# A change to a kernel

A Trainium2 kernel in raw Bass. Each change is traced through the code before it is run; then its result is given, and at the end why.

## The inputs

From the reference program:

~~~python
D_MODEL = 1024
BATCH = 1
SEQ = 512
DEPTH = 2
HEAD_DIM = 64
MLA_HEADS = 8
MLA_NOPE = 64
MLA_ROPE = 32
MLA_V = 64
MLA_Q_LORA = 384
MLA_KV_LORA = 256
ROPE_THETA = 10000.0
SWA_HEADS = 8
SWA_KV_HEADS = 2
SWA_WINDOW = 128
REL_BUCKETS = 32
REL_MAX_DIST = 128
FOX_HEADS = 16
D_FF = 4 * D_MODEL
D_PLE = 256
BLOCK_Q = 128
DN_ALPHA = (2 * DEPTH) ** 0.25
DN_BETA = (8 * DEPTH) ** -0.25
NORM_EPS = 1e-5
NEG_INF = -1e30
N_EVEN = (DEPTH + 1) // 2
N_ODD = DEPTH // 2
EVEN_SPLIT = (MLA_Q_LORA, MLA_KV_LORA, MLA_ROPE, SWA_HEADS * HEAD_DIM,
              SWA_KV_HEADS * HEAD_DIM, SWA_KV_HEADS * HEAD_DIM)
EVEN_IN = MLA_Q_LORA + MLA_KV_LORA + MLA_ROPE + (SWA_HEADS + 2 * SWA_KV_HEADS) * HEAD_DIM
EVEN_MIX = MLA_HEADS * MLA_V + SWA_HEADS * HEAD_DIM
ODD_SPLIT = (FOX_HEADS * HEAD_DIM, FOX_HEADS * HEAD_DIM, FOX_HEADS * HEAD_DIM, FOX_HEADS)
ODD_IN = 3 * FOX_HEADS * HEAD_DIM + FOX_HEADS
ODD_MIX = FOX_HEADS * HEAD_DIM
DEPTH_2 = 1
CHUNK = 64
HEAD_SIZE = 64
def setup_inputs(seed=0):
    out = dict(first_inputs(seed))
    for name, value in second_inputs(seed + 1).items():
        if name != "x":
            out[name + "_2"] = value
    return out
def setup_inputs(seed=0):
    import zlib
    import numpy as np
    out = dict(_drawn_inputs(seed))
    spreads = {}
    factors = {'rel_bias': 2.815,
     'ev_q_norm': 8.0,
     'ev_kv_norm': 8.0,
     'ev_sinks': 60.774,
     'ple_b_gate': 8.0,
     'b_gate_2': 3.838,
     'aaa_a0_2': 4.518,
     'k_k_2': 41.613,
     'k_a_2': 4.059,
     'ln_x_g_2': 4.556,
     'ln_x_b_2': 8.0,
     'conv_b_2': 5.172,
     'conv_ln_g_2': 3.585,
     'conv_ln_b_2': 8.0,
     'norm_ff_g_2': 3.524}
    for name, (base, spread) in spreads.items():
        noise = np.random.default_rng([zlib.crc32(name.encode()), seed]).standard_normal(out[name].shape)
        drawn = base * np.exp(spread * noise) if base else spread * noise
        out[name] = __import__('jax').numpy.asarray(drawn.astype(out[name].dtype))
    for name, factor in factors.items():
        out[name] = (out[name] * factor).astype(out[name].dtype)
    return out
~~~

## The kernel

This version passes the check below. Parts that the changes do not touch are left out, as marked.

~~~python
from contextlib import ExitStack
import numpy as np
import concourse.bass as bass
from concourse import mybir
F32 = mybir.dt.float32
F32R = mybir.dt.float32r
ALU = mybir.AluOpType
ACT = mybir.ActivationFunctionType
AX = mybir.AxisListType.X
P = 128
T = 512
D = 1024
NC = D // P
NB = T // P
SLOTS = 4
ALPHA = 4 ** 0.25
# ... lines 17 to 20 left out
class Idx:
    def __init__(self, turn, k):
        self.turn, self.k = turn, k
    def __add__(self, n):
        return Idx(self.turn, self.k + n)
    @property
    def v(self):
        return self.turn * 4 + self.k
    def over4(self):
        return self.turn + self.k // 4
    def over2(self):
        return self.turn * 2 + self.k // 2
class Walk:
    def __init__(self):
        self.p = 0
        self.g = 0
        self.mid = 0
        self.od = 0
        self.op = 0
        self.h = 0
        self.norm = 0
        self.nsq = 0
        self.u = 0
# ... lines 44 to 49 stand in the diff
        full -= 1
    if full >= 2:
        with eng.Fori(0, full) as t:
            for k in range(4):
                body(Idx(t, k))
    else:
        full = 0
    for j in range(4 * full, n):
        body(Idx(0, j))
# ... lines 59 to 61 left out
for _n, _c in (("q_norm", 3), ("kv_norm", 2), ("ln1_g", 16), ("ln1_b", 16), ("ln2_g", 16), ("ln2_b", 16),
# ... lines 63 to 70 left out
class Chain:
    def __init__(self, eng, sem):
        self.eng, self.sem, self.n, self.turn, self.per = eng, sem, 0, 0, 0
    def link(self, ins):
        self.n += 1
        ins.then_inc(self.sem, 1)
        self.eng.wait_ge(self.sem, self.turn * self.per + self.n)
# ... lines 78 to 95 left out
def build(nc, A, n_panels, b2_start):
    ctx = ExitStack()
    with ctx:
        def sb(name, shape, dt=F32, at=ctx):
            return at.enter_context(nc.sbuf_tensor("sb_" + name, shape, dt))
        def sem(name):
            return ctx.enter_context(nc.semaphore(name))
        raw = sb("raw", [P, SLOTS, D])
        wh = sb("wh", [P, SLOTS, D], F32R)
        wl = sb("wl", [P, SLOTS, D], F32R)
        x = sb("x", [P, NC, T])
        bh = [sb(f"bh{i}", [P, NC, T], F32R) for i in range(2)]
        bl = [sb(f"bl{i}", [P, NC, T], F32R) for i in range(2)]
        par = sb("par", [P, NPAR])
        ident = sb("ident", [P, P])
        ones = sb("ones", [P, P])
        mask = sb("mask", [P, P])
        t2 = sb("t2", [P, 2, T])
        sq = sb("sq", [P, 2, T])
        eps = sb("eps", [P, 4])
        w4 = sb("w4", [P, 4 * T])
        s1, s1c, sd, rs = (w4[:, i * T:(i + 1) * T] for i in range(4))
        psum = ctx.enter_context(nc.psum_tensor("banks", [P, 8, T], F32))
        def pcol(name, c=0):
            o = PAR[name][0]
            if isinstance(c, Idx):
                c = c.v
            return par[:, o + c:o + c + 1] if isinstance(c, int) else par[:, bass.ds(c + o, 1)]
# ... lines 124 to 126 left out
            pj = sb("pj", [P, NC, T], F32, part)
# ... lines 128 to 147 left out
                bias = sb("bias", [P, 8, 2 * P], F32, swa)
# ... lines 149 to 189 left out
        hi_ready, lo_ready = sem("hi_ready"), sem("lo_ready")
        panel_done, mid_done = sem("panel_done"), sem("mid_done")
        bank_free = [sem("bank0_free"), sem("bank1_free")]
        opnd_dve, opnd_pool = sem("opnd_dve"), sem("opnd_pool")
# ... lines 194 to 198 left out
        s1_ready, mu_done, d_ready, sq_ready, sq_used = (sem(n) for n in (
            "s1_ready", "mu_done", "d_ready", "sq_ready", "sq_used"))
        sd_ready, t_ready, nhi_ready = sem("sd_ready"), sem("t_ready"), sem("nhi_ready")
        pp_in, ph_ready, pl_ready, xn_ready, xnh_ready = (sem(n) for n in (
            "pp_in", "ph_ready", "pl_ready", "xn_ready", "xnh_ready"))
        s_ready, nm_ready, exp_done, rc_done, p_ready, pt_ready, pt_copied, o_ready, ohi_done = (sem(n) for n in (
            "s_ready", "nm_ready", "exp_done", "rc_done", "p_ready", "pt_ready", "pt_copied", "o_ready", "ohi_done"))
        qk_staged, v_staged, lat_sq, lat_ss, lat_sd, lat_t, lat_h, lat_l = (sem(n) for n in (
            "qk_staged", "v_staged", "lat_sq", "lat_ss", "lat_sd", "lat_t", "lat_h", "lat_l"))
        snk_ready, snk_done, brow_ps, brow_out, bias_in, fox_a, fox_b, const_set = (sem(n) for n in (
            "snk_ready", "snk_done", "brow_ps", "brow_out", "bias_in", "fox_a", "fox_b", "const_set"))
        brow_mm, fsel_in, qs_zero = sem("brow_mm"), sem("fsel_in"), sem("qs_zero")
        scaled, wk_in, wk_set, lora_h, lora_l, m_done, mrg_h, cw_in, yz, ysg = (sem(n) for n in (
            "scaled", "wk_in", "wk_set", "lora_h", "lora_l", "m_done", "mrg_h", "cw_in", "yz", "ysg"))
        lora_z, lora_t = sem("lora_z"), sem("lora_t")
        pair_pe, pair_act, pair_dve = sem("pair_pe"), sem("pair_act"), sem("pair_dve")
# ... lines 215 to 220 stand in the diff
        def span(kind, i):
            if kind == "swa":
                return (0, P, 0) if i == 0 else (P + 2 * P * (i - 1), 2 * P, i - 1)
            return P * (i * (i + 1) // 2), P * (i + 1), 0
        @block.sync
        def _(sp):
            for s in range(SLOTS):
                sp.dma_start(raw[:, s, :], A["w"][s]).then_inc(panel_in[s], 16)
                sp.dma_start(x[:, 2 * s:2 * s + 2, :], A["xT"][:, 2 * s:2 * s + 2, :]).then_inc(x_in[s], 16)
                if s == 0:
                    sp.dma_start(par[:, :], A["par"]).then_inc(par_in, 16)
                    sp.dma_start(ident[:, :], A["ident"]).then_inc(par_in, 16)
                    sp.dma_start(mask[:, :], A["mask"]).then_inc(par_in, 16)
            def load(q):
                s = q.k % SLOTS
                sp.wait_ge(lo_ready, (q + -3).v)
# ... lines 237 to 248 left out
        M_W, M_MM, M_P, M_TA, M_TW, M_X, M_Z, M_N = M_A, M_DG, M_R, M_B, M_K, M_BD, M_KD, M_AK
# ... lines 250 to 276 left out
        def bank(product):
# ... lines 278 to 312 left out
        def _(act):
            w = Walk()
            def split(q, forced=False):
                if isinstance(q.turn, int) and (q.v >= n_pan or (q.v == B2 + 2 and not forced)):
                    return
                s = q.k % SLOTS
                act.wait_ge(panel_in[s], q.over4() * 16 + 16)
                if q.k >= SLOTS:
                    act.wait_ge(panel_done, (q + -3).v)
                nc.scalar.copy(wh[:, s, :], raw[:, s, :]).then_inc(hi_ready, 1)
            def panels(n, body):
                p0, g0 = w.p, w.g
                def step(j):
                    split(j + (p0 + 3))
                    body(j, j + p0, (g0 + j.k) % 2)
                turns(act, n, step, w.p + n in (n_pan, B2))
                w.p += n
                w.g += n
            def up():
                u0 = w.u
                def body(j, p, b):
                    act.wait_ge(panel_done, (p + 1).v)
                    act.wait_ge(u_free, (j + (u0 + 1)).v)
                    nc.scalar.activation(sq[:, j.k % 2, :], psum[:, b, :], ACT.Relu).then_inc(bank_free[b], 1)
                panels(NC, body)
                w.u += NC
            def only_split(n):
                panels(n, lambda j, p, b: None)
            def squares(src, mean, chunks):
                for c in chunks:
                    n = w.nsq
                    if mean:
# ... lines 345 to 347 left out
                        act.wait_ge(sq_used, n - 1)
                    nc.scalar.activation(sq[:, c % 2, :], src[:, c, :], ACT.Square).then_inc(sq_ready, 1)
                    w.nsq += 1
            def root(mean):
# ... lines 352 to 357 stand in the diff
                squares(src, mean, range(NC))
                root(mean)
                if final:
# ... lines 361 to 393 stand in the diff
                    nc.scalar.activation(sq[:, 0, :], psum[:, b, :], ACT.Sigmoid,
                                         bias=pcol("ple_b", j + NC * layer)).then_inc(bank_free[b], 1)
                    act.wait_ge(xn_ready, (j + (x0 + 1)).v)
                    nc.scalar.copy(bh[1][:, j.v, :], x[:, j.v, :]).then_inc(xnh_ready, 1)
                panels(NC, body)
                w.ple += 1
            def attention(kind, units, chunk0):
                h0, g0 = w.h, w.g
                def exps(u, e, between=lambda: None):
                    n = u * 2 + (h0 + e)
                    for i in range(NB):
# ... lines 405 to 408 left out
                        nc.scalar.activation(pa[:, e, col:col + width], psum[:, 4 + i, 0:width], ACT.Exp,
                                             bias=nm[:, e, i:i + 1], accum_out=sm[:, e, i:i + 1]).then_inc(exp_done, 1)
# ... lines 411 to 422 left out
                def stage(u, e):
# ... lines 424 to 429 left out
                    last = nc.scalar.copy(qs[own, slot], qa[own, u, :])
                    if kind == "fox":
                        nc.scalar.copy(ks[own, slot], ka[own, u, :])
                        for a, dst in ((0, qs), (1, ks)):
                            k = u + (8 * a + (h0 - 16) // 2)
                            col = slice(k, k + 1) if isinstance(k, int) else bass.ds(k, 1)
                            last = nc.scalar.activation(dst[other, slot], fc[other, :], ACT.Identity,
                                                        scale=fsel[other, col], bias=fsel[other, 16 + a:17 + a])
                    last.then_inc(qk_staged, 1)
                def body(u):
# ... lines 440 to 533 left out
            act.dma_start(bias[:, :, :], bass.AP(scratch, P - 1, [[SWA_F - 1, P], [P * SWA_F, 8], [1, 2 * P]])).then_inc(bias_in, 16)
            for i in range(6):
                split(Idx(0, w.p + 3))
                b = w.g % 2
                if i == 0:
                    act.wait_ge(panel_done, w.p + 1)
                    nc.scalar.copy(ka[:, 0, :], psum[:, b, :]).then_inc(bank_free[b], 1)
                elif i == 1:
                    token_major(vs[:, :, :], b, w.p + 1)
                else:
                    act.wait_ge(panel_done, w.p + 1)
                    nc.scalar.activation(qa[:, i - 2, :], psum[:, b, :], ACT.Copy, scale=HEAD_SCALE).then_inc(bank_free[b], 1)
# ... lines 546 to 560 stand in the diff
            b = w.g % 2
            act.wait_ge(fsel_in, 32)
            act.wait_ge(panel_done, w.p + 1)
            nc.scalar.activation(ft[:, 0, :], psum[:, b, :], ACT.Identity, bias=fsel[:, 18:19]).then_inc(bank_free[b], 1)
# ... lines 565 to 569 left out
            nc.scalar.activation(ft[:, 2, :], ft[:, 1, :], ACT.Exp, scale=-1.0).then_inc(act_step, 1)
            act.wait_ge(act_step, 2)
            nc.scalar.activation(ft[:, 1, :], ft[:, 2, :], ACT.Ln, bias=1.0).then_inc(fox_a, 1)
            for grp in range(GROUPS):
                p0, g0 = w.p, w.g
                def queries(j, p, b):
                    act.wait_ge(panel_done, (p + 1).v)
                    nc.scalar.activation(qa[:, j.v, :], psum[:, b, :], ACT.Copy, scale=HEAD_SCALE).then_inc(bank_free[b], 1)
                act.wait_ge(qk_staged, 16 + 8 * grp)
                panels(4, queries)
                only_split(4)
                act.wait_ge(v_staged, 8 + 8 * grp)
                for i in range(2):
                    split(Idx(0, w.p + 3))
                    split(Idx(0, w.p + 4))
                    act.wait_ge(panel_done, w.p + 2)
                    for t in range(2):
                        b = w.g % 2
                        nc.scalar.copy(va[:, 2 * t:2 * t + 2, 2 * P * i:2 * P * (i + 1)],
                                       psum[:, b, :].rearrange("p (a n) -> p a n", a=2)).then_inc(bank_free[b], 1)
# ... lines 590 to 596 stand in the diff
            act.dma_start(wm[:, :, :], A["wm"]).then_inc(wk_in, 16)
            act.dma_start(o64[:, :], A["o64"]).then_inc(wk_in, 16)
            norm(x, False, ((xn_ready, 16),))
            act.wait_ge(scaled, 1)
            split(Idx(0, B2 + 2), forced=True)
            act.wait_ge(scaled, 2)
            for i, dst in enumerate((la, rn, zr, zv)):
                split(Idx(0, w.p + 3))
                b = w.g % 2
                act.wait_ge(panel_done, w.p + 1)
                if i >= 2:
                    act.wait_ge(wk_set, 1)
                nc.scalar.copy(dst, psum[:, b, :]).then_inc(bank_free[b], 1)
# ... lines 610 to 621 left out
            def pair(c):
                p0, g0, m0 = w.p, w.g, w.mid
# ... lines 624 to 697 left out
            g0 = w.g
            def sigmoid(j, p, b):
                if j.k % 2 == 0:
                    act.wait_ge(panel_done, (p + 1).v)
                    act.wait_ge(bank_free[1 - b], (j + (g0 - 3)).over2() + 1)
                    nc.scalar.activation(sq[:, j.k // 2, :], psum[:, b, :], ACT.Sigmoid,
                                         bias=pcol("b_gate", j.over4()) if j.k else 0.0).then_inc(bank_free[b], 1)
# ... lines 705 to 725 left out
            for part_name in MLP:
                if part_name[0] == "U":
                    up()
                else:
                    only_split(NC)
            norm(x, False, ((bank_free[w.g % 2], w.g // 2), (bank_free[1 - w.g % 2], (w.g + 1) // 2)), final=True)
        @block.vector
        def _(dve):
            w = Walk()
            chain = Chain(dve, dve_step)
            link = chain.link
            def panels(n, body, links=0):
                p0, g0 = w.p, w.g
                chain.turns(n, lambda j: body(j, j + p0, (g0 + j.k) % 2, j + g0), links)
                w.p += n
                w.g += n
# ... lines 742 to 758 stand in the diff
                    dve.wait_ge(bank_free[b], g.over2() + 1)
                    h = sq[:, j.k % 2, :]
                    nc.vector.tensor_tensor(bh[hb][:, j.v, :], h, h, ALU.mult)
                    nc.vector.tensor_tensor(t2[:, j.k % 2, :], h, h, ALU.mult).then_inc(u_free, 1)
                    dve.wait_ge(u_free, (j + (u0 + 3)).v)
                    nc.vector.tensor_tensor(bl[hb][:, j.v, :], t2[:, j.k % 2, :], bh[hb][:, j.v, :].bitcast(F32),
                                            ALU.subtract).then_inc(opnd_dve, 1)
# ... lines 766 to 771 stand in the diff
                for c in range(NC):
                    nc.vector.tensor_tensor(src[:, c, :], src[:, c, :], psum[:, 2, :], ALU.subtract).then_inc(d_ready, 1)
                dve.wait_ge(sd_ready, w.norm + 1)
                link(nc.vector.reciprocal(rs, sd))
                for c in range(NC):
                    nc.vector.scalar_tensor_tensor(src[:, c, :], src[:, c, :], pcol(*gcol(c)), rs,
                                                   ALU.mult, ALU.mult).then_inc(t_ready, 1)
                w.norm += 1
                w.mean += 1
                w.op += NC
            def rms_norm(gain, final=False):
                dve.wait_ge(sd_ready, w.norm + 1)
                link(nc.vector.reciprocal(rs, sd))
                for c in range(NC):
                    dst = x[:, c, :] if final else t2[:, c % 2, :]
                    if c >= 2 and not final:
                        dve.wait_ge(opnd_pool, w.op + c - 1)
# ... lines 789 to 797 stand in the diff
                def body(j, p, b, g):
                    dve.wait_ge(bank_free[b], g.over2() + 1)
                    link(nc.vector.tensor_tensor(t2[:, 0, :], sq[:, 0, :], pj[:, j.v, :], ALU.mult))
                    nc.vector.tensor_tensor(x[:, j.v, :], x[:, j.v, :], t2[:, 0, :], ALU.add).then_inc(xn_ready, 1)
                    dve.wait_ge(xnh_ready, (j + (x0 + 1)).v)
                    nc.vector.tensor_tensor(bl[1][:, j.v, :], x[:, j.v, :], bh[1][:, j.v, :].bitcast(F32),
                                            ALU.subtract).then_inc(opnd_dve, 1)
                panels(NC, body, links=1)
                w.ple += 1
                w.od += NC
            def attention(kind, units, chunk0):
                h0, g0 = w.h, w.g
# ... lines 810 to 880 left out
            def rotate(dst, b, scale):
# ... lines 882 to 884 left out
                for d in dst:
                    last = nc.vector.tensor_tensor(d, rt[64:96, 0, :], rt[64:96, 1, :], ALU.add)
# ... lines 887 to 933 left out
            link(nc.vector.reciprocal(s1, s1c))
            for c in range(5):
                col = pcol("kv_norm", c) if c < 2 else pcol("q_norm", c - 2)
                nc.vector.scalar_tensor_tensor(lat[:, c, :], lat[:, c, :], col, rs if c < 2 else s1,
                                               ALU.mult, ALU.mult).then_inc(lat_t, 1)
            for c in range(5):
                dve.wait_ge(lat_h, c + 1)
                nc.vector.tensor_tensor(latl[:, c, :], lat[:, c, :], lath[:, c, :].bitcast(F32), ALU.subtract).then_inc(lat_l, 1)
# ... lines 942 to 944 left out
            dve.wait_ge(brow_mm, 1)
            dve.wait_ge(bias_in, 64)
            nc.vector.tensor_scalar(nsink[:, :], sink[:, :], -1.0, None, ALU.mult)
# ... lines 948 to 963 stand in the diff
            dve.wait_ge(fsel_in, 32)
            link(nc.vector.memset(fone, 1.0))
            dve.wait_ge(fox_a, 1)
            link(nc.vector.scalar_tensor_tensor(ft[:, 2, :], ft[:, 0, :], 0.0, ft[:, 1, :], ALU.min, ALU.subtract))
            nc.vector.tensor_tensor_scan(fc[:, :], fone, ft[:, 2, :], 0.0, ALU.mult, ALU.add).then_inc(fox_b, 1)
            for grp in range(GROUPS):
                skip(4)
                dve.wait_ge(qk_staged, 16 + 8 * grp)
                def keys(j, p, b, g):
                    dve.wait_ge(panel_done, (p + 1).v)
                    nc.vector.tensor_copy(ka[:, j.v, :], psum[:, b, :]).then_inc(bank_free[b], 1)
# ... lines 975 to 981 stand in the diff
            for q, gains in ((B2 + 2, (0, 1)), (B2 + 3, (2, 2))):
                s = q % SLOTS
                dve.wait_ge(panel_in[s], q // SLOTS * 16 + 16)
                for k in range(NC):
                    if gains[0] == gains[1]:
                        c = slice(k * P, k * P + P)
                        last = nc.vector.tensor_scalar(raw[:, s, c], raw[:, s, c], pcol("mu_lora", gains[0] * NC + k),
                                                       None, ALU.mult)
                        continue
                    for e in range(2):
                        c = slice(k * P + 64 * e, k * P + 64 * e + 64)
                        last = nc.vector.tensor_scalar(raw[:, s, c], raw[:, s, c], pcol("mu_lora", gains[e] * NC + k),
                                                       None, ALU.mult)
                last.then_inc(scaled, 1)
# ... lines 996 to 1020 left out
            V = nc.vector
            def pair(c):
                g0 = w.g
# ... lines 1024 to 1057 left out
                st.did(pair_dve, "ready", V.scalar_tensor_tensor(sq[:, 1, :], psum[:, 7, :], 64.0, zv, ALU.mult, ALU.mult))
# ... lines 1059 to 1135 left out
            p0, g0 = w.p, w.g
            def branches(c):
# ... lines 1138 to 1143 left out
                def taps(some):
                    for tap in some:
                        dst = t2[:, 0, :] if tap % 2 else y[:, c, :]
                        if tap == 1:
                            ins = V.tensor_scalar(dst, ub[:, tap:tap + T], cw[:, c, tap:tap + 1], None, ALU.mult)
                        else:
                            ins = V.scalar_tensor_tensor(dst, ub[:, tap:tap + T], cw[:, c, tap:tap + 1], dst, ALU.mult, ALU.add)
# ... lines 1151 to 1170 left out
            norm(lambda c: ("cln_g", c), y)
            for c in range(NC):
                dve.wait_ge(ysg, c + 1)
                V.tensor_tensor(y[:, c, :], y[:, c, :], sq[:, c % 2, :], ALU.mult).then_inc(yz, 1)
            def merged(j, p, b, g):
                slot = j.k % 2
                dve.wait_ge(panel_done, (p + 1).v)
                V.tensor_tensor(t2[:, slot, :], psum[:, b, :], sg[:, j.v, :], ALU.mult).then_inc(bank_free[b], 1)
                dve.wait_ge(bank_free[b], g.over2() + 1)
                V.tensor_tensor(mg[:, j.v, :], mg[:, j.v, :], t2[:, slot, :], ALU.add).then_inc(m_done, 1)
                dve.wait_ge(mrg_h, (j + 1).v)
# ... lines 1182 to 1194 stand in the diff
            w = Walk()
            def low(q, forced=False):
                if isinstance(q.turn, int) and (q.v >= n_pan or (q.v == B2 + 2 and not forced)):
                    return
                s = q.k % SLOTS
                pool.wait_ge(hi_ready, (q + 1).v)
                nc.gpsimd.tensor_tensor(wl[:, s, :], raw[:, s, :], wh[:, s, :].bitcast(F32), ALU.subtract).then_inc(lo_ready, 1)
            def panels(n):
                p0 = w.p
                turns(pool, n, lambda j: low(j + (p0 + 3)), w.p + n in (n_pan, B2))
                w.p += n
            def norm(bo, src=x, between=lambda c: None):
                for c in range(NC):
                    between(c)
                    pool.wait_ge(nhi_ready, NC * w.norm + c + 1)
                    y_c = t2[:, c % 2, :] if src is t2 else src[:, c, :]
                    nc.gpsimd.tensor_tensor(bl[bo][:, c, :], y_c, bh[bo][:, c, :].bitcast(F32),
                                            ALU.subtract).then_inc(opnd_pool, 1)
                w.norm += 1
                w.op += NC
            def attention(kind, units):
                h0, q0, v0 = w.h, w.qs, w.vs
# ... lines 1217 to 1234 left out
                def scale(u, e):
# ... lines 1236 to 1241 left out
                def body(u):
# ... lines 1243 to 1280 left out
            panels(6)
            w.g += 6
            attention("swa", 4)
            panels(NC)
# ... lines 1285 to 1294 stand in the diff
            pool.dma_start(fsel[:, 0:18], A["fsel"]).then_inc(fsel_in, 16)
            pool.dma_start(fsel[:, 18:19], A["bf"]).then_inc(fsel_in, 16)
            panels(1)
            w.g += 1
# ... lines 1299 to 1306 left out
            norm(0, t2)
            low(Idx(0, B2 + 2), forced=True)
# ... lines 1309 to 1332 left out
            p0 = w.p
# ... lines 1334 to 1342 left out
            norm(1, y, between)
            panels(NC)
            panels(NC)
            norm(0, t2)
            panels(8 * NC)
        @block.tensor
        def _(pe):
            w = Walk()
            def three(out, hi_a, lo_a, hi_b, lo_b, first, last):
                nc.tensor.matmul(out, hi_a, hi_b, start=first, stop=False)
                nc.tensor.matmul(out, hi_a, lo_b, start=False, stop=False)
                return nc.tensor.matmul(out, lo_a, hi_b, start=False, stop=last)
# ... lines 1355 to 1360 stand in the diff
                    p, b = j + p0, (g0 + j.k) % 2
                    s = p.k % SLOTS
                    pe.wait_ge(lo_ready, (p + 1).v)
                    bank_wait(b, j + g0)
                    for k in range(NC):
                        if ready:
                            pe.wait_ge(ready[0], ready[1] + k + 1)
                        c = slice(k * P, k * P + P)
                        last = three(psum[:, b, :], wh[:, s, c], wl[:, s, c], bh[bo][:, k, :], bl[bo][:, k, :],
                                     k == 0, k == NC - 1)
                    last.then_inc(panel_done, 1)
                turns(pe, n, step)
                w.p += n
                w.g += n
            def token_major(bo):
# ... lines 1376 to 1379 left out
                for tb in range(NB):
                    r = slice(tb * P, tb * P + P)
                    for k in range(NC):
                        c = slice(k * P, k * P + P)
                        last = three(psum[:, b, r], bh[bo][:, k, r], bl[bo][:, k, r], wh[:, s, c], wl[:, s, c],
# ... lines 1385 to 1388 left out
            def token_major_wide(bo):
                for half_k in range(2):
                    s = w.p % SLOTS
                    pe.wait_ge(lo_ready, w.p + 1)
                    for tb in range(NB):
# ... lines 1394 to 1399 left out
                        for i in range(4):
                            k = 4 * half_k + i
                            c = slice(i * 2 * P, i * 2 * P + 2 * P)
                            last = three(psum[:, b, cols], bh[bo][:, k, r], bl[bo][:, k, r], wh[:, s, c], wl[:, s, c],
# ... lines 1404 to 1407 left out
            def short(tiles, hi, lo, n_k):
                s = w.p % SLOTS
                pe.wait_ge(lo_ready, w.p + 1)
                for t in range(tiles):
                    b = w.g % 2
                    bank_wait(b, Idx(0, w.g))
                    for k in range(n_k):
                        c = slice((t * n_k + k) * P, (t * n_k + k + 1) * P)
                        last = three(psum[:, b, :], wh[:, s, c], wl[:, s, c], hi[:, k, :], lo[:, k, :], k == 0, k == n_k - 1)
                    last.then_inc(mid_done if t < tiles - 1 else panel_done, 1)
                    w.g += 1
                w.mid += tiles - 1
                w.p += 1
            def norm_mean():
# ... lines 1422 to 1427 stand in the diff
                for c in range(NC):
                    pe.wait_ge(sq_ready, w.nsq + c + 1)
                    nc.tensor.matmul(psum[:, 3, :], ones[:, :], sq[:, c % 2, :], start=(c == 0), stop=(c == NC - 1)).then_inc(sq_used, 1)
                w.nsq += NC
                w.norm += 1
            def attention(kind, units):
                h0, g0, q0, v0 = w.h, w.g, w.qs, w.vs
                def scores(u, e, i):
# ... lines 1436 to 1446 left out
                    if kind == "swa":
# ... lines 1448 to 1450 left out
                        last = nc.tensor.matmul(out, ident[:, :], bias[:, k, lo_c:2 * P].rearrange("p a b -> p (a b)"),
                                                start=False, stop=True)
                    else:
                        last = nc.tensor.matmul(out[:, width - P:width], ident[:, :], mask[:, :], start=False, stop=True)
                    last.then_inc(s_ready, 1)
                def turn(u, e, i):
# ... lines 1457 to 1461 left out
                    for c in range(0, width, P):
                        last = nc.tensor.transpose(psum[:, 2 + i % 2, c:c + P], pa[:, e, col + c:col + c + P], ident[:, :])
                    last.then_inc(pt_ready, 1)
                def values(u, e, i):
# ... lines 1466 to 1474 left out
                    for c in range(0, width, P):
                        last = nc.tensor.matmul(psum[r, b, i * P:i * P + P], vs[:, kb + c // P, r], w4[:, col + c:col + c + P],
# ... lines 1477 to 1489 left out
                def body(u):
# ... lines 1491 to 1516 left out
            for grp in range(GROUPS):
# ... lines 1518 to 1520 left out
                for t in range(2):
                    b = w.g % 2
                    bank_wait(b, Idx(0, w.g))
                    for a in range(2):
                        r = slice((2 * t + a) * P, (2 * t + a + 1) * P)
                        for k in range(2):
                            c = slice(k * 2 * P, (k + 1) * 2 * P)
                            last = three(psum[:, b, a * 2 * P:(a + 1) * 2 * P], lath[:, k, r], latl[:, k, r], wh[:, s, c], wl[:, s, c],
                                         k == 0, k == 1)
                    last.then_inc(panel_done if t else mid_done, 1)
                    w.g += 1
                w.mid += 1
# ... lines 1533 to 1536 left out
            pe.wait_ge(bias_in, 64)
            nc.tensor.matmul(psum[0:8, 3, 0:SWA_F], relb[:, :], oneh[:, :], start=True, stop=True).then_inc(brow_mm, 1)
            panels(1, 1)
            token_major(1)
# ... lines 1541 to 1562 stand in the diff
                panels(NC, 0, ready=(opnd_pool, w.op))
                w.op += NC
                w.od += NC
            feed_forward_and_gate(0)
            panels(1, 1, ready=(opnd_dve, w.od - NC))
            for grp in range(GROUPS):
                panels(8, 1)
# ... lines 1570 to 1576 stand in the diff
            panels(4, 0, ready=(opnd_pool, w.op))
            w.op += NC
            pe.wait_ge(wk_in, 32)
            pe.wait_ge(lora_l, 2)
            def pair(c):
                p0, g0 = w.p, w.g
                def tile_bank(i):
                    b = (g0 + i) % 2
                    pe.wait_ge(bank_free[b], c * 3 + (g0 + i) // 2)
                    return b
                def dense_part(b, s, ks):
                    for k in ks:
                        cols = slice(k * P, k * P + P)
                        last = three(psum[:, b, :], wh[:, s, cols], wl[:, s, cols], bh[0][:, k, :], bl[0][:, k, :],
# ... lines 1591 to 1620 left out
            def mean(c):
                st.wait(half_act, c, "o")
                st.wait(half_dve, c, "s8")
                st.did(post_pe, "mean", nc.tensor.matmul(psum[:, 2, :], o64[:, :], zr, start=True, stop=True))
# ... lines 1625 to 1806 left out
    A = {"w": stream}
# ... lines 1808 to 1811 left out
    src = {"q_norm": "ev_q_norm", "kv_norm": "ev_kv_norm", "ln1_g": "ln1_g", "ln1_b": "ln1_b", "ln2_g": "ln2_g",
           "ln2_b": "ln2_b", "ple_b": "ple_b_gate", "norm_mix": "norm_mix_g_2", "b_gate": "b_gate_2",
           "mu_rkv": "mu_rkv_2", "mu_lora": "mu_lora_2", "w0": "decay_w0_2", "a0": "aaa_a0_2", "k_k": "k_k_2",
           "k_a": "k_a_2", "r_k": "r_k_2", "lnx_g": "ln_x_g_2", "lnx_b": "ln_x_b_2", "conv_b": "conv_b_2",
           "cln_g": "conv_ln_g_2", "cln_b": "conv_ln_b_2", "norm_ff": "norm_ff_g_2", "norm_fin": "norm_final_g_2"}
# ... lines 1817 to 1851 left out
    A = {n: nc.dram_tensor(n, a.shape, mybir.dt.from_np(a.dtype), kind="ExternalInput").ap() for n, a in arrays.items()}
# ... lines 1853 to 1856 left out
~~~

## The check

Each version is built for the chip and then run in the instruction-level simulator with its race detector on. The run must end, and the outputs must be finite and agree with the reference within bounds. A version can fail by a data race, a semaphore race, a deadlock, NaN or inf, wrong values, a read of memory that it has not written, or a refusal by the build. The simulator fills memory that was never written with NaN and refuses most reads of bytes that still belong to an earlier tile.

## Change 1, to the kernel above

~~~diff
--- before.py
+++ after.py
@@ -44,6 +44,7 @@
         self.ple = 0
         self.nd = 0
         self.mean = 0
+        self.ln = 0
 def turns(eng, n, body, peel_last=False):
     full = n // 4
     if peel_last and n % 4 == 0:
@@ -215,6 +216,8 @@
         post_pe, post_act, post_dve = sem("post_pe"), sem("post_act"), sem("post_dve")
         half_pe, half_act, half_dve, half_pool = sem("half_pe"), sem("half_act"), sem("half_dve"), sem("half_pool")
         stored = sem("stored")
+        ln_part, ln_shift, ln_d, ln_sq, ln_sq_used, ln_sums, ln_mu, ln_ss, ln_dsq, ln_var, ln_sub = (sem(n) for n in (
+            "ln_part", "ln_shift", "ln_d", "ln_sq", "ln_sq_used", "ln_sums", "ln_mu", "ln_ss", "ln_dsq", "ln_var", "ln_sub"))
         block = ctx.enter_context(nc.Block())
         n_pan = n_panels
         MLP = ("U0", "U1", "D0", "U2", "D1", "U3", "D2", "D3")
@@ -352,6 +355,44 @@
                 act.wait_ge(sq_used, w.nsq)
                 nc.scalar.activation(sd, psum[:, 3, :], ACT.Sqrt, bias=eps_col[mean]).then_inc(sd_ready, 1)
                 w.norm += 1
+            def stream_squares():
+                n0 = NC * w.ln
+                def square(c):
+                    act.wait_ge(ln_d, n0 + c + 1)
+                    if c >= 2:
+                        act.wait_ge(ln_sq_used, (NC - 1) * w.ln + c - 1)
+                    nc.scalar.activation(sq[:, c % 2, :], x[:, c, :], ACT.Square).then_inc(ln_sq, 1)
+                for j in range(NC):
+                    split(Idx(0, w.p + 3))
+                    for c in {3: (0, 1, 2), 4: (3,), 5: (4,), 6: (5,), 7: (6,)}.get(j, ()):
+                        square(c)
+                    w.p += 1
+                    w.g += 1
+                return square
+            def stream_norm(square, bcol, ple_layer=None):
+                if ple_layer is not None:
+                    split(Idx(0, w.p + 3))
+                square(NC - 1)
+                act.wait_ge(ln_mu, w.ln + 1)
+                nc.scalar.activation(sd, psum[:, 2, :], ACT.Square).then_inc(ln_dsq, 1)
+                act.wait_ge(ln_var, w.ln + 1)
+                nc.scalar.activation(sd, s1, ACT.Sqrt, bias=eps[:, 0:1]).then_inc(sd_ready, 1)
+                w.ln += 1
+                w.norm += 1
+                if ple_layer is not None:
+                    for i in range(4):
+                        projected(0, i)
+                for c in range(NC):
+                    act.wait_ge(t_ready, NC * (w.norm - 1) + c + 1)
+                    nc.scalar.activation(bh[0][:, c, :], x[:, c, :], ACT.Identity, bias=pcol(*bcol(c)))
+                    nc.scalar.activation(x[:, c, :], x[:, c, :], ACT.Identity, bias=pcol(*bcol(c))).then_inc(nhi_ready, 1)
+                    if ple_layer is not None and c < 4:
+                        projected(1, c)
+                if ple_layer is not None:
+                    split(Idx(0, w.p + 4))
+                    w.mid += 6
+                    w.p += 2
+                    w.g += 8
             def norm(src, mean, after=(), bcol=None, bo=0, final=False):
                 for sema, n in after:
                     act.wait_ge(sema, n)
@@ -361,33 +402,24 @@
                     return
                 for c in range(NC):
                     act.wait_ge(t_ready, NC * (w.norm - 1) + c + 1)
-                    if mean:
-                        nc.scalar.activation(bh[bo][:, c, :], src[:, c, :], ACT.Identity, bias=pcol(*bcol(c)))
-                        nc.scalar.activation(src[:, c, :], src[:, c, :], ACT.Identity, bias=pcol(*bcol(c))).then_inc(nhi_ready, 1)
-                    else:
-                        nc.scalar.copy(bh[bo][:, c, :], t2[:, c % 2, :]).then_inc(nhi_ready, 1)
+                    nc.scalar.copy(bh[bo][:, c, :], t2[:, c % 2, :]).then_inc(nhi_ready, 1)
             def silu(c):
                 act.wait_ge(t_ready, NC * (w.norm - 1) + c + 1)
                 nc.scalar.activation(sq[:, c % 2, :], y[:, c, :], ACT.Sigmoid, bias=pcol("cln_b", c))
                 nc.scalar.activation(y[:, c, :], y[:, c, :], ACT.Identity, bias=pcol("cln_b", c)).then_inc(ysg, 1)
                 act.wait_ge(yz, c + 1)
                 nc.scalar.copy(bh[1][:, c, :], y[:, c, :]).then_inc(nhi_ready, 1)
-            def ple(layer):
+            def ple_high(layer):
                 act.wait_ge(pp_in, 16 * (layer + 1))
                 nc.scalar.copy(ph[:, :, :], praw).then_inc(ph_ready, 1)
-                p0, g0 = w.p, w.g
-                for q in range(2):
-                    split(Idx(0, p0 + q + 3))
-                    for i in range(4):
-                        if i < 3:
-                            act.wait_ge(mid_done, w.mid + 3 * q + i + 1)
-                        else:
-                            act.wait_ge(panel_done, p0 + q + 1)
-                        b = (g0 + i) % 2
-                        nc.scalar.copy(pj[:, 4 * q + i, :], psum[:, b, :]).then_inc(bank_free[b], 1)
-                w.mid += 6
-                w.p += 2
-                w.g += 8
+            def projected(q, i):
+                if i < 3:
+                    act.wait_ge(mid_done, w.mid + 3 * q + i + 1)
+                else:
+                    act.wait_ge(panel_done, w.p + q + 1)
+                b = (w.g + i) % 2
+                nc.scalar.copy(pj[:, 4 * q + i, :], psum[:, b, :]).then_inc(bank_free[b], 1)
+            def ple(layer):
                 x0 = NC * w.ple
                 def body(j, p, b):
                     act.wait_ge(panel_done, (p + 1).v)
@@ -546,15 +578,17 @@
                 w.p += 1
                 w.g += 1
             attention("swa", 4, 4)
-            only_split(NC)
             def feed_forward_and_gate(layer):
-                norm(x, True, (), lambda c: ("ln1_b", NC * layer + c))
+                stream_norm(stream_squares(), lambda c: ("ln1_b", NC * layer + c))
                 for part_name in MLP:
-                    if part_name[0] == "U":
+                    if part_name == "D3":
+                        ple_high(layer)
+                        last_square = stream_squares()
+                    elif part_name[0] == "U":
                         up()
                     else:
                         only_split(NC)
-                norm(x, True, (), lambda c: ("ln2_b", NC * layer + c))
+                stream_norm(last_square, lambda c: ("ln2_b", NC * layer + c), ple_layer=layer)
                 ple(layer)
             feed_forward_and_gate(0)
             split(Idx(0, w.p + 3))
@@ -590,7 +624,6 @@
                         w.g += 1
                     w.p += 2
                 attention("fox", 4, 4 * grp)
-            only_split(NC)
             feed_forward_and_gate(1)
             st = Steps(act, pair_act, post_act, half_act)
             act.wait_ge(xn_ready, 16)
@@ -742,17 +775,53 @@
             def skip(n):
                 w.p += n
                 w.g += n
-            def residual(scale, total):
-                if total:
-                    link(nc.vector.memset(s1, 0.0))
+            def residual(scale):
                 def body(j, p, b, g):
                     dve.wait_ge(panel_done, (p + 1).v)
                     nc.vector.scalar_tensor_tensor(x[:, j.v, :], x[:, j.v, :], scale, psum[:, b, :],
                                                    ALU.mult, ALU.add).then_inc(bank_free[b], 1)
-                    if total:
-                        dve.wait_ge(bank_free[b], g.over2() + 1)
-                        link(nc.vector.tensor_tensor(s1, s1, x[:, j.v, :], ALU.add))
-                panels(NC, body, links=int(total))
+                panels(NC, body)
+            def residual_streamed(scale):
+                n0, q0 = NC * w.ln, (NC - 1) * w.ln
+                def less_shift(c):
+                    nc.vector.scalar_tensor_tensor(x[:, c, :], psum[:, 4, :], -4.0, x[:, c, :],
+                                                   ALU.mult, ALU.add).then_inc(ln_d, 1)
+                def sum_d(a, c):
+                    dve.wait_ge(ln_d, n0 + c + 1)
+                    ins = nc.vector.tensor_tensor(s1, a, x[:, c, :], ALU.add)
+                    if c == NC - 2:
+                        ins.then_inc(ln_sums, 1)
+                    else:
+                        link(ins)
+                def sum_squares(c):
+                    dve.wait_ge(ln_sq, n0 + c + 1)
+                    a = sq[:, 0, :] if c == 1 else s1c
+                    nc.vector.tensor_tensor(s1c, a, sq[:, c % 2, :], ALU.add).then_inc(ln_sq_used, 2 if c == 1 else 1)
+                    dve.wait_ge(ln_sq_used, q0 + c + 1)
+                for j in range(NC):
+                    g = w.g + j
+                    b = g % 2
+                    dve.wait_ge(panel_done, w.p + j + 1)
+                    nc.vector.scalar_tensor_tensor(x[:, j, :], x[:, j, :], scale, psum[:, b, :],
+                                                   ALU.mult, ALU.add).then_inc(bank_free[b], 1)
+                    dve.wait_ge(bank_free[b], g // 2 + 1)
+                    if j == 1:
+                        nc.vector.tensor_tensor(s1, x[:, 0, :], x[:, 1, :], ALU.add).then_inc(ln_part, 1)
+                    elif j == 2:
+                        dve.wait_ge(ln_shift, w.ln + 1)
+                        for c in range(3):
+                            less_shift(c)
+                        dve.wait_ge(ln_d, n0 + 1)
+                        sum_d(x[:, 0, :], 1)
+                        sum_d(s1, 2)
+                    elif j >= 3:
+                        less_shift(j)
+                        if j < NC - 1:
+                            sum_d(s1, j)
+                        for c in {3: (1, 2), 4: (3,), 5: (4,), 6: (5, 6)}.get(j, ()):
+                            sum_squares(c)
+                w.p += NC
+                w.g += NC
             def up(hb):
                 u0, d0 = w.u, w.od
                 def body(j, p, b, g):
@@ -766,6 +835,28 @@
                 panels(NC, body)
                 w.u += NC
                 w.od += NC
+            def norm_streamed(gcol):
+                m0 = NC * w.ln
+                def less_mean(c):
+                    nc.vector.tensor_tensor(x[:, c, :], x[:, c, :], psum[:, 2, :], ALU.subtract).then_inc(ln_sub, 1)
+                dve.wait_ge(ln_mu, w.ln + 1)
+                less_mean(0)
+                dve.wait_ge(ln_dsq, w.ln + 1)
+                dve.wait_ge(ln_ss, w.ln + 1)
+                nc.vector.tensor_tensor(s1, psum[:, 3, :], sd, ALU.subtract).then_inc(ln_var, 1)
+                less_mean(1)
+                less_mean(2)
+                dve.wait_ge(sd_ready, w.norm + 1)
+                link(nc.vector.reciprocal(rs, sd))
+                for c in range(NC):
+                    dve.wait_ge(ln_sub, m0 + c + 1)
+                    nc.vector.scalar_tensor_tensor(x[:, c, :], x[:, c, :], pcol(*gcol(c)), rs,
+                                                   ALU.mult, ALU.mult).then_inc(t_ready, 1)
+                    if c + 3 < NC:
+                        less_mean(c + 3)
+                w.norm += 1
+                w.ln += 1
+                w.op += NC
             def norm(gcol, src=x):
                 nc.vector.tensor_copy(s1c, s1).then_inc(s1_ready, 1)
                 dve.wait_ge(mu_done, w.mean + 1)
@@ -789,9 +880,10 @@
                     nc.vector.scalar_tensor_tensor(dst, x[:, c, :], pcol(gain, c), rs, ALU.mult, ALU.mult).then_inc(t_ready, 1)
                 w.norm += 1
                 w.op += NC
-            def ple(layer):
+            def ple_low(layer):
                 dve.wait_ge(ph_ready, layer + 1)
                 nc.vector.tensor_tensor(pl[:, :, :], praw, ph[:, :, :].bitcast(F32), ALU.subtract).then_inc(pl_ready, 1)
+            def ple(layer):
                 w.p += 2
                 w.g += 8
                 x0 = NC * w.ple
@@ -948,16 +1040,20 @@
             nc.vector.tensor_tensor(brow[:, :], psum[0:8, 3, 0:SWA_F], negm[:, :], ALU.add).then_inc(brow_ps, 1)
             skip(6)
             attention("swa", 4, 4)
-            residual(ALPHA, True)
+            residual_streamed(ALPHA)
             def feed_forward_and_gate(layer):
-                norm(lambda c: ("ln1_g", NC * layer + c))
+                norm_streamed(lambda c: ("ln1_g", NC * layer + c))
                 for part_name in MLP:
                     q = int(part_name[1])
                     if part_name[0] == "U":
                         up(1 + q % 2)
                     else:
-                        residual(ALPHA if q == 0 else 1.0, q == 3)
-                norm(lambda c: ("ln2_g", NC * layer + c))
+                        if q == 3:
+                            ple_low(layer)
+                            residual_streamed(1.0)
+                        else:
+                            residual(ALPHA if q == 0 else 1.0)
+                norm_streamed(lambda c: ("ln2_g", NC * layer + c))
                 ple(layer)
             feed_forward_and_gate(0)
             skip(1)
@@ -975,7 +1071,7 @@
                 panels(4, keys)
                 skip(4)
                 attention("fox", 4, 4 * grp)
-            residual(ALPHA, True)
+            residual_streamed(ALPHA)
             feed_forward_and_gate(1)
             st = Steps(dve, pair_dve, post_dve, half_dve)
             wait_tile = lambda b, count: dve.wait_ge(bank_free[b], count)
@@ -1182,13 +1278,13 @@
                 V.tensor_tensor(ml[:, j.v, :], mg[:, j.v, :], mh[:, j.v, :].bitcast(F32), ALU.subtract).then_inc(opnd_dve, 1)
             panels(NC, merged)
             w.od += NC
-            residual(1.0, False)
+            residual(1.0)
             rms_norm("norm_ff")
             for part_name in MLP:
                 if part_name[0] == "U":
                     up(1 + int(part_name[1]) % 2)
                 else:
-                    residual(1.0, False)
+                    residual(1.0)
             rms_norm("norm_fin", final=True)
         @block.gpsimd
         def _(pool):
@@ -1285,10 +1381,11 @@
             w.g += NC
             def feed_forward_and_gate(layer):
                 norm(0)
+                pool.dma_start(praw, A["pT"][:, 2 * layer:2 * layer + 2, :]).then_inc(pp_in, 16)
                 panels(8 * NC)
+                panels(1)
                 norm(0)
-                pool.dma_start(praw, A["pT"][:, 2 * layer:2 * layer + 2, :]).then_inc(pp_in, 16)
-                panels(2)
+                panels(1)
                 panels(NC)
                 w.g += 8 * NC + 8 + NC
             feed_forward_and_gate(0)
@@ -1355,6 +1452,21 @@
             def bank_wait(b, g):
                 if not isinstance(g.turn, int) or g.v >= 2:
                     pe.wait_ge(bank_free[b], g.over2())
+            def arriving(bo, ready):
+                for j in range(2):
+                    pe.wait_ge(lo_ready, w.p + j + 1)
+                    bank_wait((w.g + j) % 2, Idx(0, w.g + j))
+                for k in range(NC):
+                    pe.wait_ge(ready[0], ready[1] + k + 1)
+                    c = slice(k * P, k * P + P)
+                    for j in range(2):
+                        s, b = (w.p + j) % SLOTS, (w.g + j) % 2
+                        last = three(psum[:, b, :], wh[:, s, c], wl[:, s, c], bh[bo][:, k, :], bl[bo][:, k, :],
+                                     k == 0, k == NC - 1)
+                        if k == NC - 1:
+                            last.then_inc(panel_done, 1)
+                w.p += 2
+                w.g += 2
             def panels(n, bo, ready=None):
                 p0, g0 = w.p, w.g
                 def step(j):
@@ -1422,6 +1534,22 @@
                 pe.wait_ge(s1_ready, w.mean + 1)
                 w.mean += 1
                 nc.tensor.matmul(psum[:, 2, :], ones[:, :], s1c, start=True, stop=True).then_inc(mu_done, 1)
+            def panels_and_sums(bo):
+                def total(bank, term, start, stop):
+                    return nc.tensor.matmul(psum[:, bank, :], ones[:, :], term, start=start, stop=stop)
+                panels(3, bo)
+                pe.wait_ge(ln_part, w.ln + 1)
+                total(4, s1, True, True).then_inc(ln_shift, 1)
+                panels(NC - 3, bo)
+                pe.wait_ge(ln_sums, w.ln + 1)
+                total(2, s1, True, False)
+                pe.wait_ge(ln_sq_used, (NC - 1) * (w.ln + 1))
+                total(3, s1c, True, False)
+                pe.wait_ge(ln_d, NC * (w.ln + 1))
+                total(2, x[:, NC - 1, :], False, True).then_inc(ln_mu, 1)
+                pe.wait_ge(ln_sq, NC * (w.ln + 1))
+                total(3, sq[:, (NC - 1) % 2, :], False, True).then_inc(ln_ss, 1)
+                w.ln += 1
             def norm(mean):
                 if mean:
                     norm_mean()
@@ -1541,22 +1669,24 @@
             panels(4, 1)
             pe.wait_ge(bias_in, 80)
             attention("swa", 4)
-            panels(NC, 0)
             def feed_forward_and_gate(layer):
-                norm(True)
+                panels_and_sums(0)
                 for part_name in MLP:
                     q = int(part_name[1])
                     if part_name[0] == "U":
-                        panels(NC, 0, ready=(opnd_pool, w.op) if q == 0 else None)
                         if q == 0:
+                            arriving(0, (opnd_pool, w.op))
                             w.op += NC
+                        panels(NC - 2 * (q == 0), 0)
                         w.ud = w.od = w.od + NC
                         if q == 0:
                             w.d0 = w.od - NC
                     else:
                         pe.wait_ge(opnd_dve, w.d0 + NC * (q + 1))
-                        panels(NC, 1 + q % 2)
-                norm(True)
+                        if q == 3:
+                            panels_and_sums(1 + q % 2)
+                        else:
+                            panels(NC, 1 + q % 2)
                 pe.wait_ge(pl_ready, layer + 1)
                 short(4, ph, pl, 2)
                 short(4, ph, pl, 2)
@@ -1570,7 +1700,6 @@
                 token_major_wide(1)
                 token_major_wide(1)
                 attention("fox", 4)
-            panels(NC, 0)
             feed_forward_and_gate(1)
             st = Steps(pe, pair_pe, post_pe, half_pe)
             norm(False)
~~~

### Trace

1. Hunks in order.
- `Walk` gains `ln`, and eleven semaphores `ln_*` are added.
- ACT gains `stream_squares` and `stream_norm` (sq, sd, s1, banks 2 and 0/1). Its `norm` loses the mean branch of the loop. `ple` splits into `ple_high`, `projected` and `ple`.
- ACT's `only_split(NC)` before each feed-forward, and D3, become `stream_squares`.
- DVE's `residual` loses its total. `residual_streamed` (bank 4, s1, s1c, x) and `norm_streamed` (banks 2, 3) are added, and `ple_low` is moved before D3.
- Pool issues the praw DMA after the first norm. Its two panels around the second norm are split 1+1.
- PE gains `arriving` (two panels at once) and `panels_and_sums` (banks 4, 2, 3), and drops `norm(True)`.

2. Panel counts. ACT's `stream_squares` makes eight `split(Idx(0, w.p + 3))` with `w.p += 1` each, as `only_split` did. In ln2 it adds one split at w.p+3 and, after the loop, one at w.p+4, then `w.p += 2`. Pool runs 64 lows in `panels(8 * NC)`, one, the norm, one, then eight: the same order. The w.p+4 split waits for panel_done w.p+1. The first `short` reaches that once ACT has emptied its first two tiles in `projected(0, i)`, which comes earlier on ACT. The PE needs `pl_ready`, which DVE posts before D3. No cycle here.

3. Is the streaming loop free of deadlock? Trip j=1: DVE posts ln_part. PE, after three panels, runs `total(4, s1, True, True)` and posts ln_shift. DVE j=2 waits for it, and panel 2 is already issued by then.
Trip j=3: ACT's split waits for panel_done p0+3, then square(0), (1), (2) run; square(2) waits for ln_sq_used ≥ 1. DVE j=3 runs `sum_squares(1)`, which needs ln_sq 2, and that increments by 2. Then sum_squares(2) needs ln_sq 3.
Trip j=6: DVE needs square(6), which ACT runs at its j=7 after panel_done p0+7. That counts panels 0..6 only, so PE reaches it without DVE's j=7. square(6) waits for ln_sq_used 5, met by sums 1..4. The loop advances.

4. Counts per norm. ln_sq_used gains 2+1·5 = 7 = NC−1, and the second norm starts at 7 as `q0` says. ln_d, ln_sq and ln_sub each gain 8. ln_part, ln_shift, ln_sums, ln_mu, ln_ss, ln_dsq and ln_var gain one. square(7) waits for 6, meaning sum 5 has released sq slot 1. Each of these semaphores has one incrementing engine, so no wait can be met by a foreign increment.

5. Does s1 race? The PE reads it for bank 4, and DVE rewrites it in `sum_d(x[:, 0, :], 1)` only after ln_shift, which sits on that matmul. Each `sum_d` links, the last posts ln_sums, and `total(2, s1, True, False)` waits for it. DVE writes s1 again for the variance after ln_mu, posted by a later matmul on the in-order PE. ACT reads s1 after ln_var. These are ordered.

6. s1c is linked through ln_sq_used after each add, and PE waits for 7·(ln+1). sd: ACT's Square posts ln_dsq, DVE subtracts and posts ln_var, then ACT's Sqrt overwrites sd. x[c] is rewritten by `less_mean` after ln_mu. PE reached ln_mu only past ln_sq_used 7, so squares 0..6 are finished. Chunk 7 is rewritten after ln_ss, which follows ln_sq 8. No access is loose.

7. Arithmetic. The ones matrix must hold 1/1024 for the former mean to work; s1 at ln_part sums 256 channels, so −4 times it removes their mean. Bank 2 gathers chunks 0..6 and then x[7]; bank 3 gathers squares 0..6 and then square 7. The variance is mean(d²) − mean(d)², and `less_mean` removes the remaining mean. The value is algebraically the former one. The filling of `eps[:, 0:1]` and of `ones` is in lines left out.

8. Operand rules. `tensor_tensor(s1, psum[:, 3, :], sd, ...)` has one PSUM input, as do less_mean and less_shift. Each matmul output is 512 fp32, one bank. Bank 2 is left open while bank 3 starts; the zero region covers one bank only, by the Trainium skill's PSUM page. `arriving` opens its two groups in banks g%2 and (g+1)%2, again separate, and posts panel_done in order.

9. Do two engines touch one bank together? PE's later work uses bank 3 and then banks 0 and 1 while DVE reads 2. But after ln_mu, ACT runs `nc.scalar.activation(sd, psum[:, 2, :], ACT.Square)`, and DVE, also released by ln_mu, runs `less_mean(0)` reading bank 2 before `dve.wait_ge(ln_dsq, ...)`. Nothing orders those two reads. The Trainium skill's PSUM page counts ScalarE-read with VectorE-read of one bank and quadrant as a collision on the chip. No bytes are written by either, so a detector that needs a write in the pair would stay silent. Whether this simulator checks read against read is not settled by the printed lines. less_mean(1) onward comes after ln_dsq.

10. The praw move. Pool now loads praw after ln1's nhi_ready. ACT copies it at D3 after pp_in, DVE takes the low part after ph_ready, and PE's shorts wait for pl_ready. The definition of praw is left out. If it views pj, `projected` writes pj only after a short, hence after both reads. Overlap with t2, used by `up`, would fail, but no printed line shows that.

11. The removed waits. `s1_ready`, `mu_done`, d_ready and sq_ready now serve only the later norms. PE and DVE both dropped their `mean` steps, and ACT and PE both dropped their `nsq` steps. norm and t_ready advance on ACT and DVE through `w.norm` in the new functions. PE's `w.op` is advanced in the q==0 branch. `panels(NC - 2 * (q == 0), 0)` issues the other six. The counters agree.

12. bh[0] rewriting: before ln1, PE's eight panels on bh[0] precede ln_mu; in ln2, its U panels are long past. sq slot 1, read by PE for bank 3, is next written after a later panel_done. Both are covered by PE order.

13. Weighing. Waits, counts and arithmetic close. The riskiest access is step 9's paired read of bank 2, possible on any schedule where both engines start from ln_mu; it is a fault only if read against read is judged. Next is praw's unseen placement. For the written bytes, `dve.wait_ge(ln_dsq, w.ln + 1)` closes the sd handoff. The forecast leans narrowly to a pass, with a bank conflict as the main alternative.

Verdict before the run: it passes the check (chance of passing: 57 in 100).

### Result

The version failed with a data race.

~~~text
PsumBankConflict: PSUM bank conflict (core 0): Activation READ(banks) and the earlier DVE READ(banks) both use PSUM bank 2, partitions 0-31, and nothing orders them: the earlier instruction is DVE instruction #351 and engine Activation is only synchronized with DVE instructions through #350.
Prior Instruction I-3976 : DVE TensorTensor wait:S[ln_mu]>=1 out=[dt.float32@sb_x_set:[[4096, 128], [1, 512]]] in=[dt.float32@sb_x_set:[[4096, 128], [1, 512]], dt.float32@banks_set+1024:[[4096, 128], [1, 512]]] op=AluOpType.subtract  update:S[ln_sub]++1
Current Instruction I-587 : ACT Activation wait:S[ln_mu]>=1 out=[dt.float32@sb_w4_set+1024:[[2048, 128], [1, 512]]] in=[dt.float32@banks_set+1024:[[4096, 128], [1, 512]], 0, 1, 0] func=ActivationFunctionType.Square  update:S[ln_dsq]++1
~~~

## Trying a fix

Step 9 found this fault: DVE instruction #351, `less_mean(0)`, and the Activation Square both start from `ln_mu` and read PSUM bank 2 unordered. Bank 2 has to pass from ACT to DVE, so the existing `ln_dsq` wait must precede the subtraction.

~~~diff
--- before.py
+++ after.py
@@ -841,6 +841,6 @@
                     nc.vector.tensor_tensor(x[:, c, :], x[:, c, :], psum[:, 2, :], ALU.subtract).then_inc(ln_sub, 1)
                 dve.wait_ge(ln_mu, w.ln + 1)
+                dve.wait_ge(ln_dsq, w.ln + 1)
                 less_mean(0)
-                dve.wait_ge(ln_dsq, w.ln + 1)
                 dve.wait_ge(ln_ss, w.ln + 1)
                 nc.vector.tensor_tensor(s1, psum[:, 3, :], sd, ALU.subtract).then_inc(ln_var, 1)
~~~

With the wait first, every bank 2 read on DVE follows the completed Square, in all four streamed norms. No count changes, and no cycle appears, because ACT's Square needs only `ln_mu` and its own earlier work. PE next writes bank 2 after `ln_sums`, behind these DVE reads. The remaining risk is a fault that the first one hid, chiefly the earlier `praw` load, whose placement is not printed. Chance of passing: 80 in 100.

The patched version passed the check.

The run confirms that the one moved line orders the bank 2 reads and that no fault hid behind it in the simulator; the patched version was not run on a chip. It cures the fault and gives up the overlap of `less_mean(0)` with the Square.

"must precede" is too strong: a wait on ACT for `ln_sub` would also order them. "after `ln_sums`" fails for ln2, where fox or pair work writes bank 2 next; there `panels(NC, 0, ready=(opnd_pool, w.op))` comes first and puts the PE behind the DVE reads.

## Why change 1 failed

The Trainium skill's PSUM page decides it: two engines in one bank and quadrant at once collide, reads against reads included. Before the change, the printed `norm` waited for `mu_done` and only DVE is shown reading bank 2, so the printed norm had no second reader; the Square in `stream_norm` adds one.

A chip run can go wrong when the reads overlap: the page reports `PSUM_COLLISION`, status 1004 and mostly wrong data for colliding readers.

The trace in hindsight. Step 9 found the exact pair and that nothing orders it. Its "a detector that needs a write in the pair would stay silent" is true of such a detector, and the step left open whether this one needs a write; step 13 then leaned to a pass on that open question. The PSUM page cited in the same step makes read against read an error, and the result shows that the check's data-race class covers bank conflicts, so the step should have ended in a forecast of failure. "it is a fault only if read against read is judged" in step 13 is false for the chip: by that page overlapping reads collide, whatever a detector judges.

Step 13's claim that `dve.wait_ge(ln_dsq, w.ln + 1)` closes the sd handoff is true, but in the failing version that wait stood after `less_mean(0)` and so did not order that read of bank 2.

Step 10's worry over the praw placement named no fault: the patched version keeps that move, and it passed the simulator.

To carry over. When a change lets a second engine access the same PSUM bank and 32-partition quadrant, check that completion waits order the two engines' accesses; a shared release from the matmul does not, and read against read counts.
